# A change to a kernel

A Trainium2 kernel in raw Bass. Each change is traced through the code before it is run; then its result is given, and at the end why.

## The inputs

From the reference program:

~~~python
D_MODEL = 1024
BATCH = 1
SEQ = 512
DEPTH = 1
CONV_CH = D_MODEL
CONV_WIDTH = 31
N_HEADS = 16
HEAD_DIM = 64
ATTN_DIM = N_HEADS * HEAD_DIM
DILATION_GROUPS = ((128, 1), (512, 4), (2048, 16))
ATTN_BLOCK = 128
D_FF = 2816
FFN_CONV_WIDTH = 3
EPS = 1e-6
SPLITS = (2 * CONV_CH, 2 * CONV_CH + ATTN_DIM, 2 * CONV_CH + 2 * ATTN_DIM, 2 * CONV_CH + 3 * ATTN_DIM)
IN_COLS = 2 * CONV_CH + 3 * ATTN_DIM + 2 * D_MODEL
DEPTH_2 = 2
CHUNK = 64
Q_BLOCK = 128
N_MIXERS = 3
HEAD_DIM_2 = D_MODEL // N_HEADS
INNER = N_HEADS * HEAD_DIM_2
IDX_HEADS = 8
IDX_DIM = 64
TOPK_MAX = 256
DIFF_HEADS = N_HEADS // 2
DIFF_DIM = HEAD_DIM_2
ROPE_THETA = 10000.0
LN_EPS = 1e-5
RMS_EPS = 1e-5
ALPHA = (2.0 * DEPTH_2) ** 0.25
BETA = (8.0 * DEPTH_2) ** -0.25
A_IN = 4 * INNER + IDX_HEADS * IDX_DIM + IDX_HEADS + IDX_DIM
B_IN = 4 * INNER
C_IN = 4 * INNER
_drawn_inputs = setup_inputs
def setup_inputs(seed=0):
    out = dict(first_inputs(seed))
    for name, value in second_inputs(seed + 1).items():
        if name != "x":
            out[name + "_2"] = value
    return out
def setup_inputs(seed=0):
    import zlib
    import numpy as np
    out = dict(_drawn_inputs(seed))
    spreads = {}
    factors = {'gate_b': 8.0, 'conv_b': 3.847, 'q_norm_g': 3.914, 'k_norm_g': 3.407, 'ffn_conv_b': 3.867}
    for name, (base, spread) in spreads.items():
        noise = np.random.default_rng([zlib.crc32(name.encode()), seed]).standard_normal(out[name].shape)
        drawn = base * np.exp(spread * noise) if base else spread * noise
        out[name] = __import__('jax').numpy.asarray(drawn.astype(out[name].dtype))
    for name, factor in factors.items():
        out[name] = (out[name] * factor).astype(out[name].dtype)
    return out
~~~

## The kernel

This version passes the check below. Parts that the changes do not touch are left out, as marked.

~~~python
from contextlib import ExitStack
import math
import numpy as np
import concourse.bass as bass
from concourse import mybir
ALU = mybir.AluOpType
ACT = mybir.ActivationFunctionType
F32 = mybir.dt.float32
F32R = mybir.dt.float32r
I32 = mybir.dt.int32
P = 128
S = 512
D = 1024
KT = D // P
NT = S // P
HEADS = 16
PAIRS = HEADS // 2
# ... lines 18 to 40 left out
def gate_order():
    order, g = [], 0
    for p, n in ((2, 2), (3, 1), (4, 2), (5, 1), (6, 2), (7, 8)):
        order += [("q", p), ("k", p)]
        order += [("gate", g + j) for j in range(n)]
        g += n
    assert g == 2 * KT
# ... lines 48 to 63 stand in the diff
        ahead = 1 if n + 1 < len(GROUPS) else 0
        first = a + (1 if n else 0)
        for i in range(first, b + ahead):
            order += [("val", i), ("upgate", i)]
        order += [("down", n, c) for c in range(KT)]
    return order
def chunk_plan():
    plan = []
    for c in range(KT):
        plan += [("aval", c), ("agate", c)]
    plan += [("v", c) for c in range(KT)]
    plan += [("q", 0), ("k", 0), ("q", 1), ("k", 1)]
    plan += gate_order()
    plan += [("attn_out", c) for c in range(KT)]
    plan += [("conv_out", c) for c in range(KT)]
    plan += [("out", c) for c in range(KT)]
    plan += ffn_order()
    plan += [("qi", c) for c in range(4)] + [("kiwi", 0)]
    plan += [("va", c) for c in range(KT)]
    plan += [("qa", 0), ("ka", 0), ("qa", 1), ("ka", 1)] + [("ga", c) for c in range(3)]
# ... lines 84 to 90 stand in the diff
    return plan
def chunk_width(key):
    if key[0] == "down":
        a, b = GROUPS[key[1]]
        return (b - a) * P
    return CHUNK
LAG = 0.15
def through(tokens):
    return max([at for _, _, at in tokens], default=0.0)
class Engine:
# ... lines 101 to 106 left out
    def wait(self, tokens):
        for sem, value, at in tokens:
            self.time = max(self.time, at)
            if self.reached.get(sem.name, 0) < value:
                self.reached[sem.name] = value
                self.queue.append(lambda e, s=sem, v=value: e.wait_ge(s, v))
    def run(self, fn, after=(), cost=0.1):
# ... lines 114 to 116 left out
        self.queue.append(lambda e: fn(e).then_inc(self.sem, 1))
        return (self.sem, self.count, self.time + LAG)
    def silent(self, fn, after=(), cost=0.0):
        self.wait(after)
        self.time += cost
        self.queue.append(fn)
# ... lines 123 to 127 left out
class Bank:
    def __init__(self, ap):
        self.ap = ap
        self.free = []
        self.open = False
        self.pending = False
    def release(self, tokens):
        self.free = tokens
        self.pending = False
class Block:
    def __init__(self, nc, ctx, io):
# ... lines 139 to 143 left out
        def at(name, kib, shape, dt=F32):
            return nc.alloc_sbuf_tensor_at(name, [P] + shape, dt, offset=base + int(kib * K))
# ... lines 146 to 150 left out
        self.r0 = at("r0", 76, [KT, S])
        self.r0v = at("r0v", 76, [PAIRS, NT, P])
        self.r1 = at("r1", 92, [KT, S])
        self.r1v = at("r1v", 92, [PAIRS, NT, P])
# ... lines 155 to 170 left out
        self.pt_hi = at("pt_hi", 156, [1280], F32R)
        self.pt_lo = at("pt_lo", 161, [1280], F32R)
# ... lines 173 to 179 left out
        self.ident_r = at("ident_r", 185, [P], F32R)
        self.never_r = at("never_r", 185.5, [P], F32R)
        self.never = at("never", 186, [P])
        self.half = [at(f"half{s}", 184 + 2 * s, [S]) for s in range(2)]
        self.cos = at("cos", 184, [S])
        self.sin = at("sin", 186, [S])
        self.alibi = [at(f"alibi{s}", 188 + 2 * s, [S]) for s in range(2)]
        self.stick = at("stick", 188, [1280])
        self.select = at("select", 188, [1280])
        self.pair_o = at("pair_o", 194, [S])
        self.tmp = [at(f"tmp{s}", 192 + 2 * s, [S]) for s in range(2)]
        self.vec = at("vec", 196, [NVEC])
        self.ident = at("ident", 198, [P])
        self.tri = at("tri", 198.5, [P], F32R)
        self.full = at("full", 199, [P], F32R)
        self.small = at("small", 199.5, [384])
        self.ext = [at(f"ext{s}", 201 + 2 * s, [S]) for s in range(3)]
        assert 207 * K <= 212832
        self.n_small = 0
# ... lines 199 to 207 left out
        self.pe = Engine(sem("pe_done"))
        self.act = Engine(sem("act_done"))
        self.dve = Engine(sem("dve_done"))
# ... lines 211 to 214 left out
        self.plan = chunk_plan()
# ... lines 216 to 222 left out
        self.now = 0.0
# ... lines 224 to 227 left out
    def load(self, slot, out, in_, after=()):
# ... lines 229 to 235 left out
    def mm(self, out, lhsT, rhs, start, stop, after=(), signal=False, resumed=False):
# ... lines 237 to 240 left out
    def turn(self, out, in_, ident, after=(), signal=False):
# ... lines 242 to 244 left out
    def a_op(self, out, in_, func, after=(), **kw):
        return self.act.run(lambda e: e.activation(out, in_, func, **kw), after, 0.07 + size(out) * 0.00086 + 0.09 * len(kw))
    def v_copy(self, out, in_, after=()):
        return self.dve.run(lambda e: e.tensor_copy(out, in_), after, 0.07 + size(out) * 0.0008)
    def v_tt(self, out, a, b, op, after=()):
        return self.dve.run(lambda e: e.tensor_tensor(out, a, b, op), after, 0.07 + size(out) * 0.00106)
    def v_ts(self, out, a, s1, s2, op0, op1=None, after=()):
        cost = 0.07 + size(out) * 0.0008
        if op1 is None:
            return self.dve.run(lambda e: e.tensor_scalar(out, a, s1, None, op0), after, cost)
        return self.dve.run(lambda e: e.tensor_scalar(out, a, s1, s2, op0, op1), after, cost)
    def v_stt(self, out, a, s, b, op0, op1, after=()):
        return self.dve.run(lambda e: e.scalar_tensor_tensor(out, a, s, b, op0, op1), after, 0.07 + size(out) * 0.00115)
    def v_fill(self, out, value, after=()):
        return self.dve.run(lambda e: e.memset(out, value), after, 0.07 + size(out) * 0.0006)
    def p_tt(self, out, a, b, op, after=()):
        return self.pool.run(lambda e: e.tensor_tensor(out, a, b, op), after, 0.06 + size(out) * 0.00225)
    def p_ts(self, out, a, s1, s2, op0, op1, after=()):
        return self.pool.run(lambda e: e.tensor_scalar(out, a, s1, s2, op0, op1), after, 0.06 + size(out) * 0.0012)
    def tt(self, out, a, b, op, after=()):
        ready = through(after)
        by_dve = max(self.dve.time, ready) + size(out) * 0.00106
        by_pool = max(self.pool.time, ready) + size(out) * 0.00225
        return (self.v_tt if by_dve < by_pool else self.p_tt)(out, a, b, op, after)
# ... lines 269 to 277 left out
    def bank(self):
        while True:
            banks = [b for b in self.ring if not b.open and not b.pending]
            if banks:
                b = min(banks, key=lambda b: through(b.free))
                self.pe.wait(b.free)
# ... lines 284 to 291 left out
    def acquire(self, b):
        self.need(lambda: not b.pending)
        self.pe.wait(b.free)
    def start(self, steps, time=None):
        self.resume(self.pe.time if time is None else time, steps)
    def resume(self, time, steps):
        self.now = time
        wait = next(steps, None)
# ... lines 300 to 309 left out
        while self.due and min(d[0] for d in self.due) <= self.pe.time:
# ... lines 311 to 317 left out
    def know(self, table, key):
        while key not in table:
            yield 0.3
        return table[key]
# ... lines 322 to 342 left out
    def loads(self):
        while self.n_dma < len(self.plan):
            c = self.n_dma
            if c >= 3:
                yield [(yield from self.know(self.chunk_hi, c - 3)), (yield from self.know(self.chunk_lo, c - 3))]
            self.fetch()
        self.n_streams -= 1
    def fetch(self):
        c = self.n_dma
        s = c % 3
        w = chunk_width(self.plan[c])
        after = [self.chunk_hi[c - 3], self.chunk_lo[c - 3]] if c >= 3 else []
        self.chunk_in[c] = self.load(f"w{s}", self.w_raw[s][:, 0:w], self.io["weights"][c, :, 0:w], after)
        self.n_dma += 1
    def splits(self):
        while self.n_split < len(self.plan):
            c = self.n_split
            after = [(yield from self.know(self.chunk_in, c))]
            if c >= 4:
                after.append((yield from self.know(self.chunk_done, c - 4)))
            yield after
            self.n_split += 1
            self.start(self.split(c, after), self.now)
        self.n_streams -= 1
    def split(self, c, after):
        s = c % 4
        w = chunk_width(self.plan[c])
        raw, hi, lo = self.w_raw[c % 3][:, 0:w], self.w_hi[s][:, 0:w], self.w_lo[s][:, 0:w]
        self.chunk_hi[c] = self.a_op(hi, raw, ACT.Copy, after)
        yield [self.chunk_hi[c]]
        behind = self.pool.time > self.now + 3.0 and self.dve.time < self.now + 1.0
        self.chunk_lo[c] = (self.v_tt if behind else self.p_tt)(lo, raw, hi.bitcast(F32), ALU.subtract, after + [self.chunk_hi[c]])
    def take(self, key):
        c = self.n_used
        assert self.plan[c] == key, (c, self.plan[c], key)
        self.n_used += 1
        return c
    def finish_tile(self, key, c, b, tok, evict):
# ... lines 381 to 383 left out
        self.start(evict(key, b, tok))
    def unit(self, c, b, k, hi, lo, ready, last):
        sl = slice(k * P, (k + 1) * P)
        wh, wl = self.w_hi[c % 4], self.w_lo[c % 4]
        self.mm(b.ap[:, :], wh[:, sl], hi(k), k == 0, False, ready(k) + [self.got(self.chunk_hi, c)])
        self.mm(b.ap[:, :], wh[:, sl], lo(k), False, False)
# ... lines 390 to 395 stand in the diff
            for k in range(n_k):
                last = k == n_k - 1
                tok = self.unit(c, b, k, hi, lo, ready, last)
                if last:
                    self.finish_tile(key, c, b, tok, evict)
                self.tick()
                yield
    def two_tiles(self, keys, hi, lo, ready, evict, n_k=KT, known=None):
        cs = [self.take(key) for key in keys]
        bs = []
        for key in keys:
            bs.append(self.bank())
            bs[-1].open = True
        for k in range(n_k):
            last = k == n_k - 1
            while known is not None and k not in known and self.in_heads:
                yield "idle"
            for key, c, b in zip(keys, cs, bs):
                tok = self.unit(c, b, k, hi, lo, ready, last)
                if last:
                    self.finish_tile(key, c, b, tok, evict)
                self.tick()
                yield
    def values(self, name, ready, v_all, out_ready, scale):
        banks = [self.psum[5], self.psum[6], self.psum[7], self.psum[2]]
        for half in range(2):
            for c4 in range(4):
                c = self.take((name, 4 * half + c4))
                wh, wl = self.w_hi[c % 4], self.w_lo[c % 4]
                for j in range(2):
                    k = 2 * c4 + j
                    cols = slice(j * S, (j + 1) * S)
                    last = k == KT - 1
                    for t in range(NT):
                        b = banks[t]
                        toks = slice(t * P, (t + 1) * P)
                        if k == 0:
                            self.acquire(b)
                            b.open = True
                        end = j == 1 and t == NT - 1
                        self.mm(b.ap[:, :], self.x_hi[:, k, toks], wh[:, cols], k == 0, False, ready(k) + [self.got(self.chunk_hi, c)])
                        self.mm(b.ap[:, :], self.x_lo[:, k, toks], wh[:, cols], False, False)
                        tok = self.mm(b.ap[:, :], self.x_hi[:, k, toks], wl[:, cols], False, last,
                                      [self.got(self.chunk_lo, c)], signal=last or end)
                        if end:
                            self.chunk_done[c] = tok
                        if last:
                            b.open = False
                            self.pace()
                            out = v_all[:, 4 * half:4 * half + 4, t, :]
                            src = b.ap[:, :].rearrange("p (a d) -> p a d", a=4)
                            after = [tok] + out_ready()
                            if t % 2 and scale is None:
                                done = self.v_copy(out, src, after)
                            elif t % 2:
                                done = self.v_ts(out, src, scale[:, t:t + 1], None, ALU.mult, after=after)
                            elif scale is None:
                                done = self.a_op(out, src, ACT.Copy, after)
                            else:
                                done = self.a_op(out, src, ACT.Identity, after, scale=scale[:, t:t + 1])
                            b.release([done])
                            for p in range(4):
                                self.v_ready.setdefault(4 * half + p, []).append(done)
                        self.tick()
                        yield
# ... lines 461 to 466 left out
        tok = self.v_ts(y.bitcast(I32), m.bitcast(I32), -0.5, MAGIC, ALU.mult, ALU.add, [ready])
        for _ in range(3):
# ... lines 469 to 480 left out
        tok = self.column_sums(b, 0, acc, True, True, ready)
        yield [tok]
        m, t = self.stat_m, self.stat_t
        tok = self.v_ts(m, b.ap[:, 0:NT], 1.0 / D, eps, ALU.mult, ALU.add, [tok])
        b.release([tok])
        tok = self.rsqrt(m, y, t, tok)
# ... lines 487 to 489 left out
    def parts(self, hi, lo, src, ready, after=(), scale=None):
        ready = list(ready) + list(after)
# ... lines 492 to 528 left out
    def load_x(self, j, after=()):
        return self.load(f"x{j}", self.r1[:, 2 * j:2 * j + 2, :], self.io["x"][:, 2 * j:2 * j + 2, :], after)
    def first_norm(self):
# ... lines 532 to 541 left out
        acc = self.ext[2]
        self.h_ready = {}
        tok = self.vec_in
        sums = {}
        for k in range(KT):
# ... lines 547 to 549 left out
            hi, lo = self.x_hi[:, k, :], self.x_lo[:, k, :]
# ... lines 551 to 553 left out
            if k in (0, 2):
                c = self.n_split
                self.n_split += 1
                hi, lo = self.w_hi[c][:, :], self.w_lo[c][:, :]
# ... lines 558 to 583 left out
    def hl(self, k):
# ... lines 585 to 587 left out
    def glu_evict(self, key, b, tok):
# ... lines 589 to 595 left out
        free = (yield from self.know(self.glu_done, c - 2)) if c >= 2 else wide
# ... lines 597 to 645 left out
        while c not in self.pad_free:
# ... lines 647 to 656 left out
        after = [tok] + (yield from self.know(self.wide_ready, "h"))
# ... lines 658 to 664 left out
        self.gate_ready[g] = self.a_op(out, out, ACT.Tanh, [t, self.gate_b_ready], scale=0.5, bias=self.half_gate_b[:, g:g + 1])
    def qk_evict(self, key, b, tok):
        kind, p = key
        j = 0 if kind == "q" else 1
        free = (yield from self.know(self.qk_ready, p - 1)) if p else []
        free = free + (self.qk_spread[p - 1] if p else self.glu_done[KT - 2] + self.glu_done[KT - 1])
        t1 = self.a_op(self.raw[j][:, :], b.ap[:, :], ACT.Copy, [tok] + free)
        t2 = self.a_op(self.tmp[j][:, :], b.ap[:, :], ACT.Square, [tok] + free)
# ... lines 673 to 702 left out
        toks = {}
# ... lines 704 to 715 left out
    def qk_scale(self, p, j, b, after, toks):
# ... lines 717 to 721 left out
        hi, lo = self.qk[p % 2][2 * j], self.qk[p % 2][2 * j + 1]
        toks[j] = yield from self.parts(hi[:, :], lo[:, :], r, [t], (yield from self.slot_free(p)))
# ... lines 724 to 736 left out
    def soft_min(self, h, i, b, off, tok):
# ... lines 738 to 740 left out
        bias, ready = self.bias(h, i)
        src = b.ap[:, off:off + n]
# ... lines 743 to 749 left out
        return self.a_op(pr, pr, ACT.Exp, [tok], scale=-1.0, bias=self.row_min[s][:, i:i + 1],
                         accum_out=self.row_sum[s][:, i:i + 1])
    def scores_a(self, h):
# ... lines 753 to 757 left out
        t3 = self.soft_min(h, 3, b0, 0, k3)
# ... lines 759 to 763 left out
        t2 = self.soft_min(h, 2, b1, 0, k2)
# ... lines 765 to 772 left out
    def scores_b(self, h):
# ... lines 774 to 776 left out
        self.s_done[h] = [k1]
        self.pace()
        t1 = self.soft_min(h, 1, b0, 0, k1)
# ... lines 780 to 797 left out
        ready = self.got(self.p_ready, h)
# ... lines 799 to 803 left out
    def turn_parts(self, h, b, a, n, tok, js):
        hi, lo = self.pt_hi[:, a:a + n], self.pt_lo[:, a:a + n]
        after = [tok] + self.pv_done.get(h - 1, []) + self.pt_extra
# ... lines 807 to 809 left out
        t2 = self.v_tt(lo, b.ap[:, 0:n], hi.bitcast(F32), ALU.subtract, after + [t])
# ... lines 811 to 831 left out
    def split_v(self, p, v_all):
        after = (yield from self.know(self.v_ready, p)) + self.pv_done.get(2 * p - 1, [])
        yield after
        his, toks = [], []
        for a in range(2):
            src = v_all[:, p, :, 64 * a:64 * a + 64]
            hi = self.v_hl[:, :, a, 64 * a:64 * a + 64]
            lo = self.v_hl[:, :, a, 64 * (1 - a):64 * (1 - a) + 64]
            his.append((hi, lo, src, self.a_op(hi, src, ACT.Copy, after)))
        for hi, lo, src, t in his:
            yield [t]
            toks += [t, self.tt(lo, src, hi.bitcast(F32), ALU.subtract, after + [t])]
        self.v_split[p] = toks
    def weigh(self, h, hi, lo, ready, b):
        p, a = h // 2, h % 2
        self.acquire(b)
        self.pe.wait(self.got(self.v_split, p))
        order = (0, 1, 3, 2)
# ... lines 850 to 856 left out
        self.pv_done[h] = [tok]
# ... lines 858 to 875 left out
        for _ in range(n):
# ... lines 877 to 880 left out
    def hold(self, most, ready, banks=()):
# ... lines 882 to 890 left out
        self.qk_ready, self.s_done, self.t_done, self.pv_done = {}, {}, {}, {}
        self.qk_spread, self.qk_raw = {}, {}
        self.bias_used, self.p_ready, self.v_split, self.o_ready, self.half_free = {}, {}, {}, {}, {}
        self.exps, self.pt_ready, self.os_ready = {}, {}, {}
        self.pt_extra = []
    def heads(self, v_all, share, slack):
        self.in_heads = True
        self.n_filled = 0
        b0, b1 = self.sbank
        t0, t1 = self.tbank
        def probs(h):
            return list(self.p_ready[h].values()) if h in self.p_ready else None
        def weights(h):
            if all((h, j) in self.pt_ready for j in range(NT)) and h // 2 in self.v_split:
                return [t for j in range(NT) for t in self.pt_ready[(h, j)]] + self.v_split[h // 2]
        self.scores_a(0)
        self.hold(3, lambda: [], [b0])
        self.scores_b(0)
        for h in range(HEADS):
            self.fill(int(share * h) - slack - self.n_filled)
            most = int(share * (h + 1)) + slack
            if h % 2 == 0:
                self.start(self.split_v(h // 2, v_all))
            if h + 1 < HEADS:
                self.before_scores(h + 1)
                self.hold(most, lambda: self.qk_ready.get((h + 1) // 2), [b0, b1])
                self.scores_a(h + 1)
                self.hold(most, lambda: [], [b0])
                self.scores_b(h + 1)
            self.hold(most, lambda: probs(h), [t0, t1])
            self.turns_a(h)
            self.hold(most, lambda: [], [t0])
            self.turns_b(h)
            self.hold(most, lambda: weights(h), [self.obank])
            self.weigh(h, self.pt_hi, self.pt_lo, lambda j: self.got(self.pt_ready, (h, j)), self.obank)
        self.in_heads = False
    def fetch_alibi(self, h):
        if h < HEADS and h not in self.alibi_in:
            s = h % 2
            self.alibi_in[h] = self.load(f"alibi{s}", self.alibi[s][:, :], self.io["alibi"][h], self.bias_used.get(h - 2, []))
    def first_mixers(self):
        self.glu_done, self.pad_free, self.conv_done = {}, {}, {}
        self.gate_slot, self.gate_ready, self.n_gates = {}, {}, 0
# ... lines 934 to 937 left out
        self.half_free = {a: [self.tri_ready, self.full_ready] for a in range(2)}
# ... lines 939 to 945 left out
        for _ in self.two_tiles(glu[0:2], self.h, self.hl, ready, self.glu_evict):
            pass
        for _ in self.tiles(glu[2:], self.h, self.hl, ready, self.glu_evict):
            pass
        self.ring = self.psum[0:2] + self.psum[3:5]
        for _ in self.values("v", ready, self.r1v, lambda: self.h_ready[KT - 1] + self.wide_ready["h"], self.h_inv):
            pass
        def evict(key, b, tok):
            return (self.gate_evict if key[0] == "gate" else self.qk_evict)(key, b, tok)
        def work():
            order = [("q", 0), ("k", 0), ("q", 1), ("k", 1)] + gate_order()
            yield from self.tiles(order, self.h, self.hl, ready, evict)
            self.h_done = [self.chunk_done[self.n_used - 1]]
            yield from self.two_tiles([("attn_out", 0), ("attn_out", 1)], self.h, self.hl, lambda k: self.got(self.os_ready, k),
# ... lines 960 to 963 left out
        for c in range(4):
            pad = self.pad_known(c)
            step = next(pad, None)
            while step is not None:
                if c in self.conv_done:
                    self.pop()
                step = next(pad, None)
            self.pt_extra += self.pad_free[c]
        self.bias = lambda h, i: (self.alibi[h % 2][:, 384 - P * i:S], [self.alibi_in[h]])
# ... lines 973 to 979 stand in the diff
            yield 0.5
        self.os_ready[p] = yield from self.parts(self.x_hi[:, p, :], self.x_lo[:, p, :], self.r1[:, p, :], self.o_ready[p],
                                                 self.h_done)
    def attn_evict(self, key, b, tok):
        g = KT + key[1]
        after = [tok, (yield from self.know(self.gate_ready, g))]
        yield after
        gt = self.gates[:, self.gate_slot[g], :]
        t = self.v_stt(gt, gt, 1.0, b.ap[:, :], ALU.add, ALU.mult, after)
        b.release([t])
        self.y_b[key[1]] = t
    def first_out(self):
        x_in = [self.load_x(j, self.got(self.os_ready, 2 * j) + self.got(self.os_ready, 2 * j + 1)) for j in range(4)]
        a_ready = {}
        def conv_norm():
            for c in range(KT):
                yield from self.pad_known(c)
            bank, bt, _ = yield from self.rms(self.ext[2][:, :], [self.conv_sq], 1e-6, self.stat_y)
            yield [bt]
            for k in range(KT):
                t = self.v_stt(self.r0[:, k, :], self.r0[:, k, :], self.v("conv_norm_g", k), bank.ap[:, :], ALU.mult, ALU.mult,
                               [bt, self.conv_done[k]])
                if k == KT - 1:
                    bank.release([t])
                self.start(conv_silu(k, t), self.now)
                yield 1.45
        def conv_silu(k, t):
            r = self.r0[:, k, :]
            th = self.ext[k % 2][:, :]
            after = [t] + ((yield from self.know(th_free, k - 2)) if k >= 2 else [])
            yield after
            t2 = self.a_op(th, r, ACT.Tanh, after, scale=0.5)
            yield [t2]
            t = self.v_stt(r, th, 1.0, r, ALU.add, ALU.mult, [t, t2])
            th_free[k] = [t]
            a_ready[k] = yield from self.parts(self.a_hi[:, k, :], self.a_lo[:, k, :], r, [t], self.pv_done[HEADS - 1])
# ... lines 1016 to 1018 left out
        for _ in self.tiles([("attn_out", c) for c in range(2, KT)], self.h, self.hl, lambda k: o_ready[k], self.attn_evict):
            pass
        o_used = self.chunk_done[self.n_used - 1]
        m_ready = {}
        def conv_evict(key, b, tok):
            c = key[1]
            ga, gb = self.gates[:, self.gate_slot[c], :], self.gates[:, self.gate_slot[KT + c], :]
            t = self.v_stt(ga, ga, 1.0, b.ap[:, :], ALU.add, ALU.mult, [tok, self.gate_ready[c]])
            b.release([t])
            t = self.v_stt(gb, gb, 2.0, ga, ALU.mult, ALU.add, [t, (yield from self.know(self.y_b, c))])
            m_ready[c] = yield from self.parts(self.x_hi[:, c, :], self.x_lo[:, c, :], gb, [t], [o_used])
        for _ in self.tiles([("conv_out", c) for c in range(KT)], lambda k: self.a_hi[:, k, :], lambda k: self.a_lo[:, k, :],
                            lambda k: self.got(a_ready, k), conv_evict):
# ... lines 1032 to 1043 left out
        def square(c, x, t):
            acc, sq = self.ext[2][:, :], self.ext[1][:, :]
# ... lines 1046 to 1053 left out
        ready = lambda k: self.got(m_ready, k)
        for _ in self.two_tiles(keys[0:2], self.h, self.hl, ready, out_evict):
            pass
        for _ in self.tiles(keys[2:], self.h, self.hl, ready, out_evict):
            pass
    def feed_forward(self):
        wide = self.ext[0][:, :]
        def norm():
            tok = yield from self.know(self.sq_tok, KT - 1)
            b, t, _ = yield from self.rms(self.ext[2][:, :], [tok], 1e-6, self.stat_y)
# ... lines 1064 to 1070 left out
        def up_evict(key, b, tok):
# ... lines 1072 to 1099 left out
            toks = yield from self.parts(self.hid_hi[g % 2][:, j, :], self.hid_lo[g % 2][:, j, :], prod, [t2],
# ... lines 1101 to 1113 left out
        self.x_ready = {}
        order = ffn_order()
# ... lines 1116 to 1135 left out
    def rope(self, j, b, tok, scale, rows):
        raw, sh, out = self.raw[j], self.turned[j], self.ext[1 + j]
        free = self.rope_free.get(j, [])
# ... lines 1139 to 1144 left out
        t1 = self.v_stt(out[r, :], b.ap[r, :], scale, self.cos[r, :], ALU.mult, ALU.mult, [tok, t, self.cos_in] + free)
        b.release([t1])
        yield [moved, self.sin_in]
        t2 = self.p_tt(sh[r, :], sh[r, :], self.sin[r, :], ALU.mult, [moved, self.sin_in])
        yield [t1, t2]
        return self.v_tt(out[r, :], out[r, :], sh[r, :], ALU.add, [t1, t2])
    def index_evict(self, key, b, tok):
        kind, c = key
        if kind == "qi":
# ... lines 1154 to 1157 left out
            toks = yield from self.parts(self.qi_hi[:, c, :], self.qi_lo[:, c, :], self.ext[1 + j][:, :], [t], self.hid_used)
# ... lines 1159 to 1167 left out
        src = self.ext[1][0:64, :]
        t1 = self.a_op(self.ki_hi[0:64, :], src, ACT.Copy, [t] + self.hid_used)
        t2 = self.a_op(self.ki_hi[64:128, :], src, ACT.Copy, [t] + self.hid_used)
        yield [t1]
        hi = self.ki_hi[0:64, :].bitcast(F32)
        t3 = self.v_tt(self.ki_lo[0:64, :], src, hi, ALU.subtract, [t, t1] + self.hid_used)
# ... lines 1174 to 1187 left out
    SOFF = (None, 0, 256, 640)
    def index_scores(self):
# ... lines 1190 to 1193 left out
        tok = {i: t0 for i in range(1, NT)}
        t1 = self.v_fill(self.select[:, 0:P], 0.0)
# ... lines 1196 to 1198 left out
        def add(n, i, hd, b, t):
            w = P * (i + 1)
            rel = self.rel[n % 4][:, 0:w]
            free = (yield from self.know(rel_free, n - 4)) if n >= 4 else []
# ... lines 1203 to 1205 left out
            acc = self.score[:, self.SOFF[i]:self.SOFF[i] + w]
            c = IDX_HEADS * i + hd
            tok[i] = self.v_stt(acc, rel, self.wi[:, c:c + 1], acc, ALU.mult, ALU.add, [t, tok[i], self.wi_ready])
# ... lines 1209 to 1228 left out
    def choose(self):
        tok = dict(self.score_done)
        for _ in range(K_TOP // 8):
# ... lines 1232 to 1242 left out
        for i in (1, 2, 3):
            src = self.score[:, self.SOFF[i]:self.SOFF[i] + P * (i + 1)]
            out = self.select[:, self.OFF[i]:self.OFF[i] + P * (i + 1)]
            self.select_ready[i] = [self.v_ts(out, src, -1e38, BIG, ALU.is_gt, ALU.mult, [tok[i]])]
            yield
    def silu_gate(self, p, b, tok):
        g = self.r1[:, p, :]
        after = [tok] + self.x_ready[p]
        yield after
        t = self.a_op(g, b.ap[:, :], ACT.Tanh, after, scale=0.5)
        yield [t]
        t = self.v_stt(g, g, 1.0, b.ap[:, :], ALU.add, ALU.mult, [t, tok])
        b.release([t])
        self.gate_ready[p] = t
    def gated(self, p):
        o = self.pair_o[:, :]
        after = self.o_ready[p] + [(yield from self.know(self.gate_ready, p))]
        yield after
        t = self.tt(o, o, self.r1[:, p, :], ALU.mult, after)
        after = [t for j in (0, 1) for t in self.rope_free.get(j, [])] if p >= 6 else []
        toks = yield from self.parts(self.o_hi[:, p, :], self.o_lo[:, p, :], o, [t], after)
        self.pair_free = toks
        self.os_ready[p] = toks
    def sparse_mixer(self):
        self.hid_used = [self.chunk_done[self.n_used - 1]]
        self.v_ready, self.gate_ready, self.select_ready = {}, {}, {}
        self.rope_free, self.qi_ready = {}, {}
        self.reset_heads()
        self.cos_in = self.load("cos", self.cos[:, :], self.io["rope"][0], self.hid_used)
        self.sin_in = self.load("sin", self.sin[:, :], self.io["rope"][1], self.hid_used)
        x_ready = self.x_ready
        def ready(k):
            return self.got(x_ready, k)
        keys = [("qi", c) for c in range(4)] + [("kiwi", 0)]
        for _ in self.two_tiles(keys[0:2], self.h, self.hl, ready, self.index_evict):
            pass
        for _ in self.tiles(keys[2:], self.h, self.hl, ready, self.index_evict):
            pass
        self.pair_free = []
        self.half_o = [self.ext[0], self.ext[0]]
        self.o_out = lambda p: (self.pair_o, self.pair_free)
        self.finish = self.gated
        done = {}
        def evict(key, b, tok):
            kind, p = key
            if kind == "ga":
                yield from self.silu_gate(p, b, tok)
                return
            j = 0 if kind == "qa" else 1
            if p:
                yield from self.know(done, (p - 1, j))
            else:
                yield from self.know(self.qi_ready, 3)
                yield from self.know(self.qi_ready, "ki")
            t = yield from self.rope(j, b, tok, -0.125 if j == 0 else 1.0, P)
            hi, lo = self.qk[p % 2][2 * j], self.qk[p % 2][2 * j + 1]
            toks = yield from self.parts(hi[:, :], lo[:, :], self.ext[1 + j][:, :], [t], (yield from self.slot_free(p)))
            self.rope_free[j] = toks
            done[(p, j)] = toks
            if (p, 0) in done and (p, 1) in done:
                self.qk_ready[p] = done[(p, 0)] + done[(p, 1)]
        def work():
            yield from self.values("va", ready, self.r0v, lambda: [], None)
            yield from self.tiles([("qa", 0), ("ka", 0), ("qa", 1), ("ka", 1)] + [("ga", c) for c in range(3)] + dsa_order(),
                                  self.h, self.hl, ready, evict)
# ... lines 1308 to 1310 left out
        self.dense = work()
        self.n_filled = 0
        self.fill(16)
        self.index_scores()
        self.beside = self.choose()
        self.fill(120 - 40)
# ... lines 1317 to 1323 stand in the diff
    def mix_evict(self, key, b, t):
        c = key[1]
        su, sq, acc = self.ext[0][:, :], self.ext[1][:, :], self.ext[2][:, :]
        u = self.r0[:, c, :]
        t = self.v_stt(u, self.x_hi[:, c, :].bitcast(F32), 2.0 * ALPHA, b.ap[:, :], ALU.mult, ALU.add,
                       [t] + self.v_split[PAIRS - 1])
        b.release([t])
        t = self.v_stt(u, self.x_lo[:, c, :].bitcast(F32), 2.0 * ALPHA, u, ALU.mult, ALU.add, [t])
# ... lines 1332 to 1339 stand in the diff
        self.u_sum[c] = self.tt(su, su, u, ALU.add, [t, self.u_sum[c - 1]])
        yield [t2]
        self.u_sq[c] = self.v_tt(acc, acc, sq, ALU.add, [t2, before])
    def project_and_norm(self, name, g, bias, finish):
        su, acc = self.ext[0][:, :], self.ext[2][:, :]
        hi, lo = (lambda k: self.o_hi[:, k, :]), (lambda k: self.o_lo[:, k, :])
        for _ in self.tiles([(name, c) for c in range(2, KT)], hi, lo, lambda k: self.os_ready[k], self.mix_evict):
            pass
        self.settle()
        b = self.bank()
        t = self.column_sums(b, 0, su, True, False, [self.u_sum[KT - 1]])
        t = self.column_sums(b, NT, acc, False, True, [self.u_sq[KT - 1]])
        mu, m, y, w, s = self.stat_u, self.stat_m, self.stat_y, self.stat_w, self.stat_t
        t1 = self.v_ts(mu, b.ap[:, 0:NT], 1.0 / D, None, ALU.mult, after=[t])
        t2 = self.v_ts(m, b.ap[:, NT:2 * NT], 1.0 / D, None, ALU.mult, after=[t])
        b.release([t2])
        t = self.v_tt(w, mu, mu, ALU.mult, [t1])
        t = self.v_tt(m, m, w, ALU.subtract, [t2, t])
        t = self.v_ts(m, m, 0.0, 4e-5, ALU.max, ALU.add, [t])
        t = self.rsqrt(m, y, s, t)
        t_n = self.v_stt(w, mu, -1.0, y, ALU.mult, ALU.mult, [t])
# ... lines 1361 to 1366 left out
        for k in range(KT):
            u = self.r0[:, k, :]
            t = self.v_stt(u, u, self.v(g, k), rb.ap[:, :], ALU.mult, ALU.mult, [tr, self.u_ready[k]])
            rb.release([t])
            t = self.v_stt(u, nb.ap[:, :], self.v(g, k), u, ALU.mult, ALU.add, [tn, t])
            nb.release([t])
            finish(k, u, self.v(bias, k), t)
    def next_x(self, k, u, bias, tok):
        hi, lo = self.x_hi[:, k, :], self.x_lo[:, k, :]
        t1 = self.a_op(hi, u, ACT.Identity, [tok], bias=bias)
        t2 = self.v_stt(lo, u, bias, hi.bitcast(F32), ALU.add, ALU.subtract, [t1])
        self.x_ready[k] = [t1, t2]
    def result(self, k, u, bias, tok):
        out = self.r1[:, k, :]
        t = self.a_op(out, u, ACT.Identity, [tok], bias=bias)
        self.stored.append(self.load(f"y{k}", self.io["out"][:, k, :], out, [t]))
# ... lines 1383 to 1385 left out
    def z_tiles(self, h):
# ... lines 1387 to 1391 left out
        toks = {}
        for j in (1, 3, 2, 0):
# ... lines 1394 to 1400 left out
            toks[j] = self.mm(z[j][:, 0:P], self.ident_r[:, :], self.never_r[:, :], False, True, signal=True, resumed=again)
        self.s_done[h] = [toks[0]]
        self.start(self.softplus(h, [(512, banks[1].ap[:, :], toks[3]), (1024, z[2], toks[2]), (0, banks[0].ap[:, :], toks[0])]))
    def softplus(self, h, zs):
        soft = self.soft
        free = (yield from self.know(self.sp_ready, h - 1)) if h else []
        self.soft_read = {}
        for n, (o, src, t) in enumerate(zs):
            yield [t] + free
            self.start(self.softplus_piece(h, n, o, src, t, free), self.now)
    def softplus_piece(self, h, n, o, src, t, free):
        so = self.soft[:, o:o + src.shape[1]]
        t1 = self.v_ts(so, src, 40.0, None, ALU.min, after=[t] + free)
        yield [t1]
        t2 = self.a_op(so, so, ACT.Exp, [t1])
        t2 = self.a_op(so, so, ACT.Ln, [t2], bias=1.0)
        yield [t2]
        t3 = self.v_tt(so, src, so, ALU.max, [t2])
        self.z_read[h] = self.z_read.get(h, []) + [t3]
        after = [t3] + ((yield from self.know(self.sums_done, h - 1)) if h else [])
        hi, lo = self.sp_hi[:, o:o + src.shape[1]], self.sp_lo[:, o:o + src.shape[1]]
        yield after
        t = self.a_op(hi, so, ACT.Copy, after)
        yield [t]
        t2 = self.tt(lo, so, hi.bitcast(F32), ALU.subtract, after + [t])
# ... lines 1426 to 1428 left out
    def stick_sums(self, h):
# ... lines 1430 to 1442 left out
            done[j] = tok
        self.sums_done[h] = [done[2]]
        for b in banks:
            b.pending = True
        def steps():
# ... lines 1448 to 1474 stand in the diff
        self.sp_ready, self.sp_part, self.sums_done, self.z_read, self.a_ready = {}, {}, {}, {}, {}
        self.rope_free = {}
        self.ring = self.psum[0:2]
        self.z_banks = [self.psum[2:5], self.psum[5:8]]
        self.pair_free = []
        self.half_o = [self.ext[0], self.ext[0]]
        self.finish = self.gated
        x_ready = self.x_ready
        never_in = self.load("never", self.never[:, :], self.io["matrices"][:, 3 * P:4 * P], x_ready[KT - 1])
        self.never_ready = self.a_op(self.ident_r[:, :], self.ident[:, :], ACT.Copy, [never_in])
        self.never_ready = self.a_op(self.never_r[:, :], self.never[:, :], ACT.Copy, [never_in])
        def ready(k):
            return x_ready[k]
# ... lines 1488 to 1494 stand in the diff
            after = [tok] + (yield from self.slot_free(p))
            yield after
            sc = 0.125 if j == 0 else 1.0
            t1 = self.a_op(hi[:, :], b.ap[:, :], ACT.Copy, after, scale=sc)
            yield [t1]
            t2 = self.v_stt(lo[:, :], b.ap[:, :], sc, hi[:, :].bitcast(F32), ALU.mult, ALU.subtract, after + [t1])
            b.release([t2])
            done[(p, j)] = [t1, t2]
# ... lines 1503 to 1505 left out
        def work():
            yield from self.tiles([("qb", 0), ("kb", 0), ("qb", 1), ("kb", 1)] + stick_order(), self.h, self.hl, ready, evict)
            yield from self.two_tiles([("out_b", 0), ("out_b", 1)], lambda k: self.o_hi[:, k, :], lambda k: self.o_lo[:, k, :],
                                      lambda k: self.got(self.os_ready, k), self.mix_evict, KT, self.os_ready)
        self.begin_norm()
# ... lines 1511 to 1525 stand in the diff
            if h in self.a_ready and h // 2 in self.v_split:
                return [t for ts in self.a_ready[h].values() for t in ts] + self.v_split[h // 2]
        for h in range(HEADS):
            self.fill(int(share * h) - slack - self.n_filled)
            most = int(share * (h + 1)) + slack
# ... lines 1531 to 1533 left out
            if h % 2 == 0:
                self.start(self.split_v(h // 2, self.r0v))
            if h + 1 < HEADS:
                self.hold(most, lambda: self.qk_ready.get((h + 1) // 2), self.z_banks[(h + 1) % 2])
# ... lines 1538 to 1546 left out
    def stick_out(self, h):
        self.weigh(h, self.pt_hi, self.pt_lo, lambda j: self.got(self.a_ready, h)[j], self.z_banks[h % 2][0])
# ... lines 1549 to 1560 left out
def build_program(nc, io):
    with ExitStack() as ctx:
# ... lines 1563 to 1566 left out
        def _(e):
            block.sp.play(e)
        @engines.tensor
        def _(e):
            block.pe.play(e)
        @engines.scalar
        def _(e):
            block.act.play(e)
        @engines.vector
        def _(e):
            block.dve.play(e)
        @engines.gpsimd
        def _(e):
# ... lines 1580 to 1614 left out
def pack_weights(inputs):
    plan = chunk_plan()
    out = np.zeros((len(plan), P, CHUNK), np.float32)
    for n, key in enumerate(plan):
# ... lines 1619 to 1676 left out
~~~

## The check

Each version is built for the chip and then run in the instruction-level simulator with its race detector on. The run must end, and the outputs must be finite and agree with the reference within bounds. A version can fail by a data race, a semaphore race, a deadlock, NaN or inf, wrong values, a read of memory that it has not written, or a refusal by the build. The simulator fills memory that was never written with NaN and refuses most reads of bytes that still belong to an earlier tile.

## Change 1, to the kernel above

~~~diff
--- before.py
+++ after.py
@@ -48,16 +48,18 @@
     return order
 def dsa_order():
     order = []
-    for p, g in ((2, 3), (3, None), (4, 4), (5, None), (6, 5), (7, 6)):
+    for p, g in ((2, 3), (3, None), (4, 4), (5, None), (6, 5), (7, None)):
         if g is not None:
             order.append(("ga", g))
         order += [("qa", p), ("ka", p)]
-    return order + [("ga", 7)]
+    return order + [("ga", 6), ("ga", 7)]
 def stick_order():
     order = []
     for p in range(2, PAIRS):
         order += [("qb", p), ("kb", p)]
-    return order
+        if p >= 4:
+            order.append(("gb", p - 4))
+    return order + [("gb", p) for p in range(4, PAIRS)]
 def ffn_order():
     order = []
     for n, (a, b) in enumerate(GROUPS):
@@ -84,7 +86,6 @@
     plan += dsa_order()
     plan += [("out_a", c) for c in range(KT)]
     plan += [("vb", c) for c in range(KT)]
-    plan += [("gb", c) for c in range(KT)]
     plan += [("qb", 0), ("kb", 0), ("qb", 1), ("kb", 1)]
     plan += stick_order()
     plan += [("out_b", c) for c in range(KT)]
@@ -390,6 +391,8 @@
         return self.mm(b.ap[:, :], wl[:, sl], hi(k), False, last, [self.got(self.chunk_lo, c)], signal=last)
     def tiles(self, keys, hi, lo, ready, evict, n_k=KT):
         for key in keys:
+            while key[0] in ("q", "k", "qa", "ka", "qb", "kb") and key[1] >= 2 and 2 * key[1] - 3 not in self.s_done:
+                yield "idle"
             c = self.take(key)
             b = self.bank()
             b.open = True
@@ -973,7 +976,7 @@
         self.before_scores = lambda h: self.fetch_alibi(h + 1)
         self.o_out = lambda p: (self.r1[:, p, :], self.v_split[p])
         self.finish = self.first_o
-        self.heads(self.r1v, 14, 8)
+        self.heads(self.r1v, 13.3, 8)
         self.fill(1000)
     def first_o(self, p):
         while not self.h_done:
@@ -1317,7 +1320,7 @@
         self.drain_aside()
         self.bias = lambda h, i: (self.select[:, self.OFF[i]:self.OFF[i] + P * (i + 1)], self.select_ready[i])
         self.before_scores = lambda h: None
-        self.heads(self.r0v, 10, 6)
+        self.heads(self.r0v, 9.3, 6)
         self.fill(1000)
     def begin_norm(self):
         self.u_ready, self.u_sum, self.u_sq = {}, {}, {}
@@ -1332,8 +1335,9 @@
         self.u_ready[c] = t
         yield [t]
         if c == 0:
-            self.u_sum[c] = self.a_op(su, u, ACT.Copy, [t] + self.half_free[0] + self.half_free[1])
-            self.u_sq[c] = self.a_op(acc, u, ACT.Square, [t])
+            after = [t] + self.half_free[0] + self.half_free[1] + list(self.gate_ready.values())
+            self.u_sum[c] = self.a_op(su, u, ACT.Copy, after)
+            self.u_sq[c] = self.a_op(acc, u, ACT.Square, after)
             return
         before = yield from self.know(self.u_sq, c - 1)
         t2 = self.a_op(sq, u, ACT.Square, [t, before])
@@ -1448,27 +1452,40 @@
             st = self.stick
             pieces = ((0, 512, banks[0].ap[:, :], done[0], banks[0], (0,)), (512, 512, banks[1].ap[:, :], done[3], banks[1], (1, 3)),
                       (1024, 256, z[2], done[2], banks[2], (2,)))
-            free = self.a_ready.get(h - 1, {})
-            after = self.pv_done.get(h - 1, [])
-            toks = {}
             ready = {}
-            for n in range(4):
-                if n < 3:
-                    o, w, src, tok, b, js = pieces[n]
-                    yield [tok] + free.get(js[0], [])
-                    toks[n] = self.a_op(st[:, o:o + w], src, ACT.Exp, [tok] + free.get(js[0], []))
-                    b.release([toks[n]])
-                if n > 0:
-                    o, w, src, tok, b, js = pieces[n - 1]
-                    hi, lo = self.pt_hi[:, o:o + w], self.pt_lo[:, o:o + w]
-                    yield [toks[n - 1]] + after
-                    t = self.a_op(hi, st[:, o:o + w], ACT.Copy, [toks[n - 1]] + after)
-                    yield [t]
-                    t2 = self.tt(lo, st[:, o:o + w], hi.bitcast(F32), ALU.subtract, [t] + after)
-                    for j in js:
-                        ready[j] = [t, t2]
+            for o, w, src, tok, b, js in pieces:
+                yield [tok] + self.pv_done.get(h - 1, [])
+                self.start(piece(o, w, src, tok, b, js, ready), self.now)
+            yield from self.know(ready, 2)
+            yield from self.know(ready, 1)
             self.a_ready[h] = ready
+        def piece(o, w, src, tok, b, js, ready):
+            hi, lo, st = self.pt_hi[:, o:o + w], self.pt_lo[:, o:o + w], self.stick[:, o:o + w]
+            after = [tok] + self.pv_done.get(h - 1, [])
+            t1 = self.a_op(hi, src, ACT.Exp, after)
+            t2 = self.a_op(st, src, ACT.Exp, after)
+            b.release([t2])
+            yield [t2]
+            t3 = self.tt(lo, st, hi.bitcast(F32), ALU.subtract, [t2] + after)
+            for j in js:
+                ready[j] = [t1, t3]
         self.start(steps())
+    def stick_gate(self, p, b, tok):
+        g, s = self.r1[:, p, :], self.ext[1 + p % 2][:, :]
+        after = [tok] + self.x_ready[p] + ([(yield from self.know(self.gate_ready, p - 2))] if p >= 2 else [])
+        yield after
+        t1 = self.v_ts(s, b.ap[:, :], -1.0, 40.0, ALU.mult, ALU.min, after)
+        t2 = self.a_op(g, b.ap[:, :], ACT.Copy, after, scale=-1.0)
+        b.release([t1, t2])
+        yield [t1]
+        t = self.a_op(s, s, ACT.Exp, [t1])
+        t = self.a_op(s, s, ACT.Ln, [t], bias=1.0)
+        yield [t, t2]
+        t = self.v_tt(s, s, g, ALU.max, [t, t2])
+        yield [t]
+        t = self.a_op(s, s, ACT.Exp, [t], scale=-1.0)
+        yield [t]
+        self.gate_ready[p] = self.v_stt(g, g, -2.0, s, ALU.mult, ALU.mult, [t])
     def stick_mixer(self):
         self.v_ready, self.gate_ready = {}, {}
         self.reset_heads()
@@ -1488,7 +1505,7 @@
         def evict(key, b, tok):
             kind, p = key
             if kind == "gb":
-                yield from self.silu_gate(p, b, tok)
+                yield from self.stick_gate(p, b, tok)
                 return
             j = 0 if kind == "qb" else 1
             hi, lo = self.qk[p % 2][2 * j], self.qk[p % 2][2 * j + 1]
@@ -1511,15 +1528,13 @@
         self.in_heads = True
         for _ in self.values("vb", ready, self.r0v, lambda: [t for k in range(KT) for t in x_ready[k]], None):
             pass
-        for _ in self.tiles([("gb", c) for c in range(KT)], self.h, self.hl, ready, evict):
-            pass
         self.dense = work()
         self.fill(32)
         self.act.silent(lambda e: e.add_instruction(mybir.InstLoadActFuncSet(
             act_func_set_id=EXP_AND_LN, name=self.nc.get_next_instruction_name(), engine=e.engine)))
         self.n_filled = 0
         self.z_tiles(0)
-        share, slack = 7, 5
+        share, slack = 9.5, 5
         def soft(h):
             return self.sp_ready[h] + self.z_read[h] if h in self.sp_ready else None
         def weights(h):
~~~

### Trace

**Step 1. Inventory.**
- `dsa_order`: ("ga", 6) moves behind ("ka", 7).
- `stick_order`: gb 0 to 3 follow kb 4 to 7, and gb 4 to 7 come last. `chunk_plan` drops the early gb block.
- `tiles`: q/k tiles with p >= 2 idle until head 2p-3 is in `s_done`.
- Shares: 14 to 13.3, 10 to 9.3, 7 to 9.5.
- `mix_evict`, c == 0: waits on all `gate_ready` tokens before writing ext[0] and ext[2].
- `stick_sums`: one coroutine per piece. Exp is taken twice from PSUM, into pt_hi (F32R) and stick.
- `stick_gate`: new; uses r1[p], ext[1 + p%2] and one ring bank.
- `stick_mixer`: gates run inside the head loop, after the EXP_AND_LN load.

**Step 2. Does the weight order still match `take`?** After vb the plan holds qb0, kb0, qb1, kb1, `stick_order()`, out_b. `work()` walks the same list, and the removed `for _ in self.tiles([("gb", c)...` matches the removed plan line. The DSA order is one shared function. `assert self.plan[c] == key` holds.

**Step 3. Can the idle loop stop the build by itself?** p = 2 needs s_done[1], set by `z_tiles(1)` in iteration 0. p = 3 needs s_done[3], set in iteration 2. p = 4 needs s_done[5], set by `z_tiles(5)` in iteration 4. Before the heads, `fill(32)` takes exactly 4 tiles x 8 units and never resumes into qb2. At h = 4, `fill` runs up to int(38) - 5 = 33 units. Unit 33 is qb4, which idles because z_tiles(5) comes later in that iteration. The printed `for _ in range(n):` bounds that loop; its idle handling is left out. z_tiles(2p) needs qk_ready[p] only when s_done[2p-1] exists, so this wait alone makes no cycle.

**Step 4. Pieces of `stick_sums`.** Removing `free` removes the wait on a_ready[h-1], which protected `stick` from being rewritten under head h-1's subtraction. The new `after` has pv_done[h-1]. That token's matmuls waited on a_ready[h-1], meaning t1 and t3 of every piece, so the order holds transitively once pv_done[h-1] exists. The loop body placing `stick_sums` is left out. `b.release([t2])` covers t1, because ScalarE is a strict FIFO with one counter. `know` is called for keys 2 and 1 but not 0. Piece 0 starts first and its t2 is earliest on ScalarE, so ready[0] is recorded earlier. hi = rounded exp, st = exp, lo = st - hi: same values as before.

**Step 5. Gate arithmetic.** g = -x, s = max(ln(1 + exp(min(-x, 40))), -x) = softplus(-x), then exp(-s) = sigmoid(x), and -2·g·s = 2x·sigmoid(x). The old form was (tanh(x/2)+1)·x, which is equal. For x = -100: s = 100, the exponential underflows towards 0, and the result stays finite.

**Step 6. ext[1] and ext[2].** Gate p waits for gate_ready[p-2], the last reader of the same slot. First use waits on x_ready[p], behind the previous norm's column sums. At the end, `mix_evict` c = 0 waits on all gates. out_b cannot finish before os_ready[7], which `gated` records only after gate_ready[7], so all eight tokens exist. The place of `self.soft` is left out.

**Step 7. The bank in `stick_gate`.** Two reads:
`t1 = self.v_ts(s, b.ap[:, :], -1.0, 40.0, ...after)` on VectorE;
`t2 = self.a_op(g, b.ap[:, :], ACT.Copy, after, scale=-1.0)` on ScalarE.
Both carry the same `after`: tok, x_ready[p], perhaps gate_ready[p-2]. Neither waits for the other. Each covers [128, 512] fp32, the whole 2 KiB bank in all four quadrants, for roughly half a microsecond. Is a read against a read harmless? The Trainium skill's PSUM page says no: ScalarE-read with VectorE-read on one bank and quadrant raises PSUM_COLLISION and mostly returns wrong data. `b.release([t1, t2])` only protects the next matmul. Elsewhere such reads are chained: `rope` gives its VectorE read `[tok, t, self.cos_in]`, `silu_gate` waits on the Tanh, and the qb eviction adds `[t1]`. Here no line closes the question.

**Step 8. When does pair_o become free?** `gated(p)` reads the single 2 KiB `pair_o` only after `know(self.gate_ready, p)`. Gate 0 now follows qb2, kb2, qb3, kb3, qb4, kb4, i.e. units 49 to 56, and qb4 needs s_done[5] from iteration 4. Heads 0 and 1 finish pair 0 in iteration 2; heads 2 and 3 deliver pair 1 in iterations 3 and 4. So pair 1 is due in `pair_o` before gate 0 has even been multiplied.
`self.o_out = lambda p: (self.pair_o, self.pair_free)` would return the initial [] then, because `pair_free` is set only after gated(0). The printed stick setup resets pair_free and does not replace o_out.

**Step 9. Following it.** The eviction in `weigh` is left out. If it uses only the returned tokens, pair 1 overwrites pair 0 before its gate. Later pairs are also written with a stale token list while `parts` in `gated` reads the buffer on ScalarE, an unordered write against a read. If it instead waits for the previous pair, head 2's result stays in z_banks[0][0], z_tiles(4) cannot take that bank, s_done[5] never appears, and gate 0 never comes: a build deadlock. The old order had every gate issued before head 0.

**Step 10. DSA gates.** ga 6 now covers units 121 to 128. Fill at h = 14 reaches int(130.2) - 6 = 124, so gate 6 can trail head 13's result, the same hazard in milder form. It depends on the left-out eviction.

**Step 11. Weighing.** The two unordered PSUM reads in `stick_gate` are fully visible and occur for all eight gates. The late gates around `pair_o` give either a race with wrong data or a deadlock, depending on unseen lines. The most supported forecast is a data race, first as a bank conflict or an unordered overwrite of `pair_o`. A build deadlock is the main alternative.

Verdict before the run: it fails with a data race (chance of passing: 14 in 100).

### Result

The version failed with a data race.

~~~text
PsumBankConflict: PSUM bank conflict (core 0): Activation READ(bank0) and the earlier DVE READ(bank0) both use PSUM bank 0, partitions 0-31, and nothing orders them: the earlier instruction is DVE instruction #1656 and engine Activation is only synchronized with DVE instructions through #1649.
Prior Instruction I-15585 : DVE TensorScalarPtr wait:S[pe_done]>=570 out=[dt.float32@ext1_124_set:[[512, 128], [1, 512]]] in=[dt.float32@bank0_set:[[512, 128], [1, 512]], -1, 40] op0=AluOpType.mult reverse0=False op1=AluOpType.min reverse1=False apply_transpose=False is_tensor_scalar_addr=False is_scalar_tensor_tensor=False is_tensor_tensor_scan=False negate_second_output=False  update:S[dve_done]++1
Current Instruction I-11789 : ACT Activation wait:S[pe_done]>=570 out=[dt.float32@r1_64_set:[[4096, 128], [1, 512]]] in=[dt.float32@bank0_set:[[512, 128], [1, 512]], 0, -1, 0] func=ActivationFunctionType.Copy  update:S[act_done]++1
~~~

## Trying a fix

Step 7 found the conflict: DVE #1656 is `t1`, the Activation to r1 is `t2`, both reading bank0 with Activation synchronized only through #1649. `t2` must wait on `t1`. Steps 8 to 10 found late gates endangering `pair_o`; each pair needs its own bytes, which its split values leave in `r0`.

~~~diff
--- before.py
+++ after.py
@@ -1259,5 +1259,5 @@
         self.gate_ready[p] = t
     def gated(self, p):
-        o = self.pair_o[:, :]
+        o = self.o_out(p)[0][:, :]
         after = self.o_ready[p] + [(yield from self.know(self.gate_ready, p))]
         yield after
@@ -1284,5 +1284,5 @@
         self.pair_free = []
         self.half_o = [self.ext[0], self.ext[0]]
-        self.o_out = lambda p: (self.pair_o, self.pair_free)
+        self.o_out = lambda p: (self.r0[:, p, :], self.v_split[p])
         self.finish = self.gated
         done = {}
@@ -1476,7 +1476,7 @@
         yield after
         t1 = self.v_ts(s, b.ap[:, :], -1.0, 40.0, ALU.mult, ALU.min, after)
-        t2 = self.a_op(g, b.ap[:, :], ACT.Copy, after, scale=-1.0)
+        yield [t1]
+        t2 = self.a_op(g, b.ap[:, :], ACT.Copy, after + [t1], scale=-1.0)
         b.release([t1, t2])
-        yield [t1]
         t = self.a_op(s, s, ACT.Exp, [t1])
         t = self.a_op(s, s, ACT.Ln, [t], bias=1.0)
~~~

The ScalarE read now waits for the VectorE read of its bank. Each pair result stays in `r0[:, p, :]`, free after `v_split[p]`, so a late gate cannot find it overwritten; `mix_evict` rewrites it behind matmuls that waited for `os_ready`. The first mixer already passes such a slice through `o_out`. Left-out eviction lines, an alias of `ext` or `soft`, or a fault in the new pieces could still fail the run, but the likeliest outcome is a pass. Chance of passing: 70 in 100.

The patched version passed the check.

The pass confirms that ordering the two reads removes the reported conflict; no version was run on a chip. The patch cures that fault and gives up the overlap of the two reads. The `r0` hunks were not tested alone, so neither the `pair_o` hazard nor their need is proven. That hazard rests on the left-out eviction in `weigh`. `pair_o` and `pair_free` stay behind without a printed use that matters.

## Why change 1 failed

The rule that decides the case is in the message and on the Trainium skill's PSUM page: two engines may not access one bank and quadrant at the same time, reads against reads included. Before the change, `silu_gate` kept to it, because its VectorE read waited on the Tanh.

A chip would be harmed when the reads overlap: that page measured PSUM_COLLISION and mostly wrong data for colliding reads.

The trace in hindsight. The forecast was right, and step 7 decided it. Recounted: qb4 starts at unit 33 against a fill limit of 38 - 5 = 33; gate 0 takes units 49 to 56; ga 6 takes 121 to 128 against 130 - 6 = 124.

Steps 8 to 10 rest partly on left-out lines: the place of `stick_out` and the eviction in `weigh`. The failing version was built and reached the simulator, so the build deadlock of step 9 did not occur. The overwrite of `pair_o` stays likely but was not shown by a run.

The patched version's pass also settles, for the checker, the `take` order, the idle loop and the per-piece `know` calls, which it leaves unchanged.

To carry over. When VectorE and ScalarE both access one PSUM bank in the same quadrant, reads included, check that one access is ordered after the other; a shared wait on the matmul and a release listing both tokens do not order the two.
